# A change to a kernel

A Trainium2 kernel in raw Bass. Each change is traced through the code before it is run; then its result is given, and at the end why.

## The inputs

From the reference program:

~~~python
D_MODEL = 1024
BATCH = 1
SEQ = 512
DEPTH = 2
HEAD_DIM = 64
GM_GROUPS = 4
GM_CHUNK = 128
GM_WIDTH = GM_GROUPS * HEAD_DIM
DA_HEADS = 4
DA_QK_DIM = HEAD_DIM // 2
DA_V_DIM = HEAD_DIM
DA_QK_WIDTH = DA_HEADS * 2 * DA_QK_DIM
DA_WIDTH = DA_HEADS * DA_V_DIM
NSA_HEADS = 8
NSA_KV_GROUPS = 2
NSA_WIDTH = NSA_HEADS * HEAD_DIM
NSA_KV_WIDTH = NSA_KV_GROUPS * HEAD_DIM
CMP_LEN = 32
CMP_STRIDE = 16
CMP_HIDDEN = 256
SLC_LEN = 64
SLC_TOPK = 16
WIN = 512
FORCE_BONUS = 1000.0
Q_BLOCK = 128
SLC_Q_BLOCK = 64
D_FF = 2816
ROPE_THETA = 10000.0
EPS = 1e-6
N_MOD = 9
D_MIX = GM_WIDTH + DA_WIDTH + NSA_WIDTH
IN_WIDTHS = (GM_WIDTH, GM_WIDTH,
             DA_QK_WIDTH, DA_QK_WIDTH, DA_WIDTH,
             NSA_WIDTH, NSA_KV_WIDTH, NSA_KV_WIDTH, NSA_KV_WIDTH,
             NSA_KV_WIDTH, NSA_KV_WIDTH, NSA_KV_WIDTH, 3 * NSA_HEADS)
D_IN = 2 * GM_WIDTH + 2 * DA_QK_WIDTH + DA_WIDTH + NSA_WIDTH + 6 * NSA_KV_WIDTH + 3 * NSA_HEADS
DEPTH_2 = 1
D_MIX_2 = D_MODEL
def setup_inputs(seed=0):
    out = dict(first_inputs(seed))
    for name, value in second_inputs(seed + 1).items():
        if name != "x":
            out[name + "_2"] = value
    return out
def setup_inputs(seed=0):
    import zlib
    import numpy as np
    out = dict(_drawn_inputs(seed))
    spreads = {}
    factors = {'gm_ln_g': 5.217, 'da_lambda': 8.0, 'da_sub_g': 4.984, 'nsa_cmp_pe': 28.253}
    for name, (base, spread) in spreads.items():
        noise = np.random.default_rng([zlib.crc32(name.encode()), seed]).standard_normal(out[name].shape)
        drawn = base * np.exp(spread * noise) if base else spread * noise
        out[name] = __import__('jax').numpy.asarray(drawn.astype(out[name].dtype))
    for name, factor in factors.items():
        out[name] = (out[name] * factor).astype(out[name].dtype)
    return out
~~~

## The kernel

This version passes the check below. Parts that the changes do not touch are left out, as marked.

~~~python
import math
from contextlib import ExitStack
import numpy as np
import concourse.bass as bass
from concourse import mybir
F32 = mybir.dt.float32
U32 = mybir.dt.uint32
F32R = mybir.dt.float32r
BF16 = mybir.dt.bfloat16
ALU = mybir.AluOpType
ACT = mybir.ActivationFunctionType
X = mybir.AxisListType.X
P = 128
D = 1024
S = 512
# ... lines 16 to 30 left out
C_IDENT, C_ONES, C_BLK, C_MASK, C_ROTD, C_ROTN = 0, 128, 256, 384, 512, 640
# ... lines 32 to 58 left out
def semaphores(nc, ctx, names):
    sems = {}
    for n in names.split():
        n, _, many = n.partition("*")
# ... lines 63 to 65 left out
def clear(nc, sems):
    with nc.Block() as block:
        @block.sync
        def _(sp):
# ... lines 70 to 85 left out
def first_modulation(nc, T):
    ROWS = 8
    with ExitStack() as ctx:
# ... lines 89 to 94 left out
        with nc.Block() as block:
            @block.sync
            def _(sp):
                sp.dma_start(T.crow[:, :], T.d["c"]).then_inc(M["lc_c"], 16)
                for j in range(ROWS):
                    if j == 2:
                        sp.dma_start(T.xT[:, :, :], T.d["xT"]).then_inc(M["lc_x"], 16)
                    if j == 4:
                        sp.dma_start(T.const[:, :], T.d["const"]).then_inc(M["lc_const"], 16)
# ... lines 104 to 114 left out
            def _(act):
# ... lines 116 to 118 left out
                for k in range(KD):
                    if k >= 2:
                        act.wait_ge(M["n_sum"], k - 1)
                    nc.scalar.activation(sq[:, k % 2], T.xT[:, k], ACT.Square).then_inc(M["n_sq"], 1)
# ... lines 123 to 129 left out
            def _(pool):
# ... lines 131 to 135 left out
            def _(pe):
                pe.wait_ge(M["lc_const"], 16)
                for k in range(KD):
                    pe.wait_ge(M["n_sq"], k + 1)
                    nc.tensor.matmul(psN[:, :], T.const[:, C_ONES:C_ONES + P], sq[:, k % 2], start=k == 0,
                                     stop=k == KD - 1).then_inc(M["n_sum"], 1)
            @block.vector
            def _(dve):
# ... lines 144 to 162 left out
class Stream:
    def __init__(self, nc, T, M, first):
        self.nc, self.T, self.M, self.first = nc, T, M, first
# ... lines 166 to 200 left out
            mm = self.products(j, c, out, xh[k], xl[k], first and c == 0, last and c == kt - 1)
        mm.then_inc(self.M["w_mm"], 1)
    def times(self, pe, i, j, out, xh, xl):
        self.slices(pe, i, j, out, [xh[:, k] for k in range(KD)], [xl[:, k] for k in range(KD)], 0, KD, True, True, None)
    def pair(self, pe, out, xh, xl, x_split, n=0, done=0, order=range(KD)):
        pe.wait_ge(self.M["w_lo"], n + 4)
        for at, k in enumerate(order):
            pe.wait_ge(x_split, done + at + 1)
            for j in range(2):
# ... lines 210 to 215 stand in the diff
    def square(self, act, o, done):
        act.wait_ge(done, o + 1)
        if o >= 3:
            act.wait_ge(self.M["n_acc"], o - 2)
        out = self.acc if o == 0 else self.sq[:, o % 2]
        self.nc.scalar.activation(out, self.T.xT[:, o], ACT.Square).then_inc(self.M["n_sq"], 1)
    def add(self, pool, o):
        pool.wait_ge(self.M["n_sq"], o + 1)
        if o >= 2:
            pool.wait_ge(self.M["n_acc"], o - 1)
        self.nc.gpsimd.tensor_tensor(self.acc, self.acc, self.sq[:, o % 2], ALU.add).then_inc(self.M["n_acc"], 1)
    def total(self, pe):
        ones = self.T.const[:, C_ONES:C_ONES + P]
        pe.wait_ge(self.M["n_acc"], KD - 2)
        self.nc.tensor.matmul(self.ps, ones, self.acc, start=True, stop=False)
        pe.wait_ge(self.M["n_sq"], KD)
        self.nc.tensor.matmul(self.ps, ones, self.sq[:, (KD - 1) % 2], start=False, stop=True).then_inc(self.M["n_sum"], 1)
    def root(self, act):
        act.wait_ge(self.M["n_sum"], 1)
        self.nc.scalar.activation(self.T.rstd[:, :], self.ps, ACT.Sqrt, bias=self.T.eps[:, 0:1]).then_inc(self.M["n_root"], 1)
# ... lines 236 to 239 left out
def norm_split(nc, T, M, u, hi, lo, gain, shift, act=None, dve=None):
    slots = u.shape[1]
    for k in range(KD + 1):
# ... lines 243 to 245 left out
        if dve is not None:
            if k < KD:
                if slots == 2 and k >= 2:
                    dve.wait_ge(M["n_lo"], k - 1)
                nc.vector.scalar_tensor_tensor(u[:, k % slots], T.xT[:, k], gain[:, k:k + 1], T.rstd[:, :],
# ... lines 251 to 262 left out
def ffn(nc, T, layer, which):
# ... lines 264 to 273 left out
    with ExitStack() as ctx:
# ... lines 275 to 286 left out
        c3.enter_context(nc.sbuf_tensor("f_hold" + str(which), [P, 2 * (KF - KL), S], F32R))
# ... lines 288 to 296 left out
        ps = ctx.enter_context(nc.psum_tensor("f_ps" + str(which), [P, 4, S], F32))
        psD = ctx.enter_context(nc.psum_tensor("f_psD" + str(which), [P, 2, S], F32))
# ... lines 299 to 302 left out
        with nc.Block() as block:
            @block.sync
            def _(sp):
# ... lines 306 to 338 left out
            def _(pool):
# ... lines 340 to 350 left out
            def _(act):
                W.ahead(act=act)
                norm_split(*norm, act=act)
                def silu(i, g):
                    act.wait_ge(M["w_mm"], i * 4 + 2 * g + 5)
                    act.wait_ge(M["f_prod"], i * 2 + g + 1)
                    nc.scalar.activation(sg[:, g], ps[:, 2 * g], ACT.Silu).then_inc(M["f_silu"], 1)
# ... lines 358 to 364 left out
                if not which:
                    act.wait_ge(M["f_lam"], 1)
                    nc.scalar.activation(lt[:, 0:2], lt[:, 0:2], ACT.Exp).then_inc(M["f_exp"], 1)
                nc.scalar.activation(lt[:, 3:4], T.eps[:, 0:1], ACT.Sqrt).then_inc(M["f_pre"], 1)
                for o in range(KD):
                    for n in range(UP + 3 + 3 * o, UP + 6 + 3 * o):
                        W.round(act, n // 4, n % 4)
                    Q.square(act, o, M["f_res"])
                Q.root(act)
# ... lines 374 to 379 stand in the diff
                with pe.Fori(1, KF // 2) as i:
                    for j in range(4):
                        pe.wait_ge(M["f_prod"], i * 2 + j // 2 + 1)
                        W.times(pe, i, j, ps[:, j], hh, hl)
                for o in range(KD):
                    if o >= 2:
                        pe.wait_ge(M["f_res"], o - 1)
                    for c, (k0, kt) in enumerate(PIECES):
                        n = UP + 3 * o + c
                        hi = [ah[:, k] if k < KL else ahe[:, k - KL] for k in range(KF)]
                        lo = [al[:, k] if k < KL else ale[:, k - KL] for k in range(KF)]
# ... lines 391 to 396 stand in the diff
                norm_split(*norm, dve=dve)
                dve.sem_inc(M["m_dot"], 1)
                def gated(i, g, hi, lo):
                    dve.wait_ge(M["f_silu"], i * 2 + g + 1)
                    dve.wait_ge(M["w_mm"], i * 4 + 2 * g + 6)
                    nc.vector.tensor_tensor(a32[:, g], sg[:, g], ps[:, 2 * g + 1], ALU.mult).then_inc(M["f_prod"], 1)
                    dve.wait_ge(M["f_prod"], i * 2 + g + 3)
                    nc.vector.tensor_copy(hi, a32[:, g]).then_inc(M["f_ahi"], 1)
                    dve.wait_ge(M["f_ahi"], i * 2 + g + 1)
# ... lines 406 to 434 left out
                for o in range(KD):
                    for _ in range(split[o]):
# ... lines 437 to 441 left out
                    if o == 2 and not which:
                        dve.wait_ge(M["f_exp"], 1)
                        link(nc.vector.tensor_tensor(lt[:, 2:3], lt[:, 0:1], lt[:, 1:2], ALU.subtract))
                        link(nc.vector.tensor_tensor(T.lam[:, 0:1], lt[:, 2:3],
                                                     T.const[:, bass.ds(layer * 2 + C_LAM, 1)], ALU.add))
                        link(nc.vector.tensor_tensor(T.lam[:, 1:2], T.par[:, P_SUBG:P_SUBG + 1],
                                                     T.const[:, bass.ds(layer * 2 + C_LAM + 1, 1)], ALU.mult))
# ... lines 449 to 457 left out
                    x = T.xT[:, o]
                    nc.vector.scalar_tensor_tensor(x, psD[:, o % 2], gate[:, o:o + 1], x, ALU.mult,
# ... lines 460 to 464 left out
def proj_mix(nc, T, layer):
    with ExitStack() as ctx:
# ... lines 467 to 487 left out
        psZ = ctx.enter_context(nc.psum_tensor("p_psZ", [P, 2, S], F32))
        psT = ctx.enter_context(nc.psum_tensor("p_psT", [P, 2, S], F32))
# ... lines 490 to 502 left out
        with nc.Block() as block:
            @block.sync
            def _(sp):
# ... lines 506 to 523 left out
            def _(pool):
# ... lines 525 to 558 left out
            def _(act):
# ... lines 560 to 571 left out
                for s in range(ROPE0 + 1, PROJ_T + 1):
                    z = Z_ORDER[s - 1]
                    act.wait_ge(M["w_mm"], s + 4)
                    if z >= DQ:
                        scale = 32 ** -0.5 if DQ <= z < DK else 64 ** -0.5 if NQ <= z < NQ + 4 else 1.0
                        nc.scalar.activation(T.z[:, z], psZ[:, (s - 1) % 2], ACT.Copy, scale=scale).then_inc(M["z_act"], 1)
                    else:
                        nc.scalar.activation(T.z[:, z], psZ[:, (s - 1) % 2], ACT.Gelu_apprx_tanh).then_inc(M["z_act"], 1)
# ... lines 580 to 592 left out
            def _(pe):
                W.ahead(pe=pe)
                def rot(n):
# ... lines 596 to 600 left out
                    nc.tensor.matmul(psR[:, n % 2], T.const[:, r:r + P], T.z[:, z], start=True,
                                     stop=True).then_inc(M["r_rot"], 1)
                def tokens(t):
                    for c, (c0, cn) in enumerate(chunks):
                        if t:
                            pe.wait_ge(M["p_tout"], 2 * (t - 1) + c + 1)
                        for k in range(KD):
                            mm = nc.tensor.matmul(psT[:, c, 0:cn], h[:, k, t * P:(t + 1) * P],
                                                  wtok[:, k, c0:c0 + cn], start=k == 0, stop=k == KD - 1)
                        mm.then_inc(M["p_tmm"], 1)
                def compress(kv):
                    pe.wait_ge(M["c_w1"], 32)
                    pe.wait_ge(M["c_pe"], 16)
                    for a in range(2):
                        for l in range(16):
                            n = 16 * kv + l
                            w = w1a[:, n] if n < 24 else w1b[:, n - 24]
                            mm = nc.tensor.matmul(hidden[:, kv, a], w[:, a * P:(a + 1) * P],
                                                  blk[:, kv, l].rearrange("p g c -> p (g c)"),
                                                  start=kv == 0 and a == 0 and l == 0, stop=kv == 1 and a == 1 and l == 15,
                                                  skip_group_check=True)
                    mm.then_inc(M["c_mm1"], 1)
                def spatial():
                    pe.wait_ge(M["r_tri"], 1)
                    for t in range(TT):
                        pe.wait_ge(M["r_vn"], t + 1)
                        for g in range(4):
                            mm = nc.tensor.matmul(psT[64 * (g % 2):64 * (g % 2) + 64, g // 2, t * P:(t + 1) * P],
                                                  T.tok[:, t, TG + 64 * g:TG + 64 * g + 64], wsT[:, g],
                                                  start=True, stop=True)
                    mm.then_inc(M["r_sg"], 1)
                def second():
                    pe.wait_ge(M["c_silu"], 2)
                    for g in range(2):
                        for a in range(2):
                            nc.tensor.matmul(psK[:, g, 0:NC], w2d[:, a], hid[:, 0, a, g, 0:NC], start=a == 0, stop=a == 1)
                    for a in range(2):
# ... lines 638 to 643 stand in the diff
                    W.times(pe, s // 4, s % 4, psZ[:, s % 2], hh, hl)
                    if s == ROPE0 - 1:
                        pe.wait_ge(M["p_wt"], 16)
                        pe.wait_ge(M["n_h"], KD)
                        for t in range(TT):
                            tokens(t)
                    if s > ROPE0:
                        rot(s - ROPE0 - 1)
                    if s == 8:
# ... lines 653 to 657 left out
                    if s == 13:
                        pe.wait_ge(M["c_k"], 4)
                        nc.tensor.matmul(psK[:, 3, 0:NC], T.const[:, C_ROTN:C_ROTN + P], kr[:, :], start=True,
                                         stop=True).then_inc(M["c_rot"], 1)
            @block.vector
            def _(dve):
# ... lines 664 to 676 left out
                for s in range(ROPE0):
                    dve.wait_ge(M["w_mm"], s + 5)
                    nc.vector.tensor_copy(T.z[:, Z_ORDER[s]], psZ[:, s % 2]).then_inc(M["z_dve"], 1)
                nc.vector.memset(T.vcmp[:, :], 0.0).then_inc(M["c_zero"], 1)
                nc.vector.memset(T.kcmp[:, :], 0.0).then_inc(M["c_zero"], 1)
                nc.vector.tensor_copy(T.maskb[:, 0:P], T.const[:, C_IDENT:C_IDENT + P]).then_inc(M["c_zero"], 1)
                nc.vector.tensor_copy(T.maskb[:, P:2 * P], T.const[:, C_MASK:C_MASK + P]).then_inc(M["c_zero"], 1)
                for t in range(TT):
                    for c, (c0, cn) in enumerate(chunks):
                        dve.wait_ge(M["p_tmm"], 2 * t + c + 1)
                        nc.vector.tensor_copy(T.tok[:, t, c0:c0 + cn], psT[:, c, 0:cn]).then_inc(M["p_tout"], 1)
# ... lines 688 to 720 left out
                for n in range(1, ROPED):
                    rope(n)
                    if n == 4:
                        dve.wait_ge(M["r_sg"], 1)
                        for a in range(2):
                            b = T.par[:, P_BS + a * P:P_BS + (a + 1) * P]
                            nc.vector.tensor_tensor(T.y[:, a].rearrange("p (n t) -> p n t", n=TT),
                                                    psT[:, a].rearrange("p (n t) -> p n t", n=TT),
# ... lines 729 to 750 left out
                for a in range(2):
                    dve.wait_ge(M["z_act"], ROPED + a + 1)
                    dve.wait_ge(M["r_y"], a + 1)
                    nc.vector.tensor_tensor(T.y[:, a], T.z[:, GU + a], T.y[:, a], ALU.mult)
        clear(nc, M)
def soft_attention(nc, T):
    U = 2 * TT
    DA_TILES, NSA_TILES = 2, 4
    TILES = DA_TILES + NSA_TILES
# ... lines 760 to 765 stand in the diff
    def turns(g):
        return g if g <= G0 else G0 + 2 * (g - G0)
    with ExitStack() as ctx:
        M = semaphores(nc, ctx, "a_s a_nm a_e a_pr a_ch a_t a_te a_pv a_o "
                                "a_cs a_cm a_ce a_cp a_ct a_cte a_gate b_sq b_sum b_root b_wide b_mm b_y")
        sb = lambda n, s: ctx.enter_context(nc.sbuf_tensor(n, s, F32))
        pb = sb("a_p", [P, SLOTS, 2, S])
        PT = sb("a_pt", [P, 2, 2, 2, TT, P])
        nm = sb("a_nm", [P, SLOTS, 4])[:, :, 0:2]
        sm = sb("a_sm", [P, SLOTS, 4])[:, :, 0:2]
# ... lines 776 to 784 left out
        psS = ctx.enter_context(nc.psum_tensor("a_psS", [P, 2, 2, S], F32))
        psT = ctx.enter_context(nc.psum_tensor("a_psT", [P, 2, S], F32))
        psO = ctx.enter_context(nc.psum_tensor("a_psO", [P, S], F32))
        psC = ctx.enter_context(nc.psum_tensor("a_psC", [P, S], F32))
        ident = T.const[:, C_IDENT:C_IDENT + P]
        csv = cs[:, :, :, :].rearrange("p i r c -> p (i r) c")[:, :, 0:NC]
        SUM0 = 256
        with nc.Block() as block:
            @block.tensor
            def _(pe):
                def scores(g):
                    da, t, i, s = place(g)
                    n = P * (i + 1)
                    for h in range(2):
# ... lines 799 to 806 left out
                        nc.tensor.matmul(psS[:, g % 2, h, 0:n], lhs, rhs, start=True, stop=True,
                                         tile_position=(p0, 0))
                    for h in range(2):
                        mm = nc.tensor.matmul(psS[:, g % 2, h, i * P:n], T.maskb[:, 0:P], T.maskb[:, P:2 * P],
                                              start=False, stop=True, skip_group_check=True)
                        mm.then_inc(M["a_s"], 1)
                def turn_probs(g):
                    da, t, i, s = place(g)
                    for h in range(1 if da else 2):
                        n = turns(g) + h
                        pe.wait_ge(M["a_pr"], n + 1)
                        if n >= 2:
                            pe.wait_ge(M["a_te"], n - 1)
                        for k in range(i + 1):
                            mm = nc.tensor.transpose(psT[:, n % 2, k * P:(k + 1) * P],
                                                     pb[:, g % SLOTS, h, k * P:(k + 1) * P], ident)
                        mm.then_inc(M["a_t"], 1)
                def values(v):
                    da, t, i, _ = place(2 * v)
# ... lines 826 to 828 left out
                    for k in range(i + 1):
                        for b in range(1 if da else 2):
                            for r in range(2):
                                c = TD + t * P + 64 * r if da else (TVS, TVW)[b] + 64 * r
                                prob = PT[:, v % 2, r, 0, k] if da else PT[:, v % 2, b, r, k]
                                mm = nc.tensor.matmul(psO[64 * r:64 * r + 64, i * P:(i + 1) * P],
# ... lines 835 to 837 left out
                                                      skip_group_check=True)
                    if not da and i == TT - 1:
                        pe.wait_ge(M["a_cte"], t + 1)
                        mm = nc.tensor.matmul(psO[:, :], T.vcmp[:, :], ctp[:, :], start=False, stop=True,
                                              skip_group_check=True)
                    mm.then_inc(M["a_pv"], 1)
                def cmp_scores(t):
# ... lines 845 to 848 left out
                    for i in range(TT):
                        mm = nc.tensor.matmul(psC[:, 64 * i:64 * i + 64], T.z[:, NQ + t, i * P:(i + 1) * P],
                                              T.kcmp[:, :], start=True, stop=True)
                    mm.then_inc(M["a_cs"], 1)
                def cmp_turn(t):
# ... lines 854 to 856 left out
                    for i in range(TT):
                        mm = nc.tensor.transpose(psC[0:64, i * P:(i + 1) * P],
                                                 cs[:, i, :, :].rearrange("p r c -> p (r c)"), ident)
                    mm.then_inc(M["a_ct"], 1)
                def da_sums():
                    pe.wait_ge(M["b_sq"], DA_TILES)
                    for t in range(DA_TILES):
                        for i in range(TT):
                            at = SUM0 + 8 * t + 2 * i
                            mm = nc.tensor.matmul(psC[:, at:at + 2], sq[:, t, i * P:(i + 1) * P],
                                                  T.const[:, C_BLK:C_BLK + 65:64], start=True, stop=True)
                    mm.then_inc(M["b_sum"], 1)
                def da_spread(t):
                    pe.wait_ge(M["b_wide"], 1)
                    pe.wait_ge(M["a_cte"], t + 1)
                    for i in range(TT):
                        mm = nc.tensor.matmul(psC[:, i * P:(i + 1) * P],
                                              wide[:, 8 * t + 2 * i:8 * t + 2 * i + 2, :].rearrange("p r d -> p (r d)"),
                                              ident, start=True, stop=True)
                    mm.then_inc(M["b_mm"], 1)
                for g in range(G + 3):
                    t, u = g // U - DA_TILES, g % U
# ... lines 879 to 896 stand in the diff
                    da, t, i, s = place(g)
                    n = P * (i + 1)
                    if g >= SLOTS:
                        act.wait_ge(M["a_t"], turns(g - SLOTS + 1))
                    for h in range(2):
                        act.wait_ge(M["a_nm"], 2 * g + h + 1)
                        nc.scalar.activation(pb[:, g % SLOTS, h, 0:n], psS[:, g % 2, h, 0:n], ACT.Exp,
                                             bias=nm[:, g % SLOTS, h:h + 1], scale=1.0,
                                             accum_out=sm[:, g % SLOTS, h:h + 1]).then_inc(M["a_e"], 1)
                def take_turned(g):
# ... lines 907 to 910 left out
                    for h in range(1 if da else 2):
                        n = turns(g) + h
                        act.wait_ge(M["a_t"], n + 1)
                        nc.scalar.activation(PT[:, v % 2, s, h, 0:i + 1, :].rearrange("p k q -> p (k q)"),
                                             psT[:, n % 2, 0:(i + 1) * P], ACT.Copy).then_inc(M["a_te"], 1)
                for g in range(G + 2):
                    t, u = g // U - DA_TILES, g % U
                    nsa = 0 <= t < NSA_TILES
                    if g < G:
# ... lines 920 to 929 left out
                    if t == 0 and u == 6:
                        act.wait_ge(M["b_sum"], 1)
                        nc.scalar.activation(root[:, :], psC[:, SUM0:SUM0 + 16], ACT.Sqrt,
                                             bias=T.eps[:, 0:1]).then_inc(M["b_root"], 1)
            @block.vector
            def _(dve):
# ... lines 936 to 938 left out
                seen = T.const[:, C_CMUL:C_CMUL + TT * NC:NC]
                nc.vector.tensor_tensor(gates, gates, seen.unsqueeze(2).to_broadcast([P, TT, 8]),
                                        ALU.mult).then_inc(M["a_gate"], 1)
                def maxima(g):
                    da, t, i, s = place(g)
                    n = P * (i + 1)
                    for h in range(2):
                        dve.wait_ge(M["a_s"], 2 * g + h + 1)
                        nc.vector.tensor_reduce(nm[:, g % SLOTS, h:h + 1], psS[:, g % 2, h, 0:n], X, ALU.max,
# ... lines 948 to 966 left out
                def cmp_maxima(t):
# ... lines 968 to 972 left out
                    add = T.const[:, C_CADD:C_CADD + TT * NC].rearrange("p (i c) -> p i c", i=TT)
                    sc = psC[:, 0:64 * TT].rearrange("p (i r c) -> p i r c", i=TT, r=2)[:, :, :, 0:NC]
# ... lines 975 to 987 left out
                def cmp_copy(t):
                    dve.wait_ge(M["a_ct"], t + 1)
                    dve.wait_ge(M["a_pv"], TT * (t + DA_TILES))
                    nc.vector.tensor_copy(ctp[:, :], psC[0:64, :]).then_inc(M["a_cte"], 1)
# ... lines 992 to 1000 left out
                def da_out(t):
                    dve.wait_ge(M["b_mm"], t + 1)
                    nc.vector.scalar_tensor_tensor(T.y[:, 2 + t], oT[:, t], T.lam[:, 1:2], psC[:, :],
                                                   ALU.mult, ALU.mult).then_inc(M["b_y"], 1)
                for g in range(G + 1):
                    t, u = g // U - DA_TILES, g % U
                    nsa = 0 <= t < NSA_TILES
                    if g < G:
# ... lines 1009 to 1025 left out
def out_proj(nc, T, at):
    with ExitStack() as ctx:
# ... lines 1028 to 1034 left out
        ps = ctx.enter_context(nc.psum_tensor("o_ps", [P, 4, S], F32))
        psN = ctx.enter_context(nc.psum_tensor("o_psN", [P, S], F32))
        Q = Sums(nc, T, M, acc[:, :], sq, psN[:, :])
        with nc.Block() as block:
            @block.sync
            def _(sp):
# ... lines 1041 to 1046 left out
            def _(act):
# ... lines 1048 to 1059 left out
            def _(pool):
                W.ahead(pool=pool)
                W.rest(pool, 0, 3)
                for o in range(KD):
                    n = o + 4
                    if n < OUT_T + 3:
                        W.rest(pool, n // 4, n % 4)
                    if 1 <= o < KD - 1:
                        Q.add(pool, o)
# ... lines 1069 to 1080 stand in the diff
                for o in range(KD):
                    dve.wait_ge(M["w_mm"], o + 5)
                    xt = T.xT[:, o]
                    nc.vector.scalar_tensor_tensor(xt, ps[:, o % 4], T.mod[:, o + 40:o + 41], xt, ALU.mult,
                                                   ALU.add).then_inc(M["o_res"], 1)
                Q.rstd(dve)
        clear(nc, M)
Z_TILES = ("G0", "G1", "A0", "A1", "Q0", "K0", "PI0", "PI1", "Q1", "K1", "CH0", "CH1", "GC0", "GC1", "GB0", "GB1")
BY_DVE = ("A0", "A1", "GC0", "GC1", "GB0", "GB1")
MIX_T = 16 + KD
def second_mix(nc, T):
# ... lines 1092 to 1109 left out
    with ExitStack() as ctx:
# ... lines 1111 to 1136 left out
        psZ = ctx.enter_context(nc.psum_tensor("m_psZ", [P, 2, S], F32))
        psS = ctx.enter_context(nc.psum_tensor("k_psS", [P, 2, S], F32))
        psT = ctx.enter_context(nc.psum_tensor("k_psT", [P, 2, S], F32))
        psO = ctx.enter_context(nc.psum_tensor("k_psO", [P, S], F32))
        psD = ctx.enter_context(nc.psum_tensor("v_psD", [P, S], F32))
# ... lines 1142 to 1146 left out
        ident = T.const[:, C_IDENT:C_IDENT + P]
        ones = T.const[:, C_ONES:C_ONES + P]
        c256 = T.const[:, C_BLK256:C_BLK256 + P]
        outs = [psZ[:, 0], psZ[:, 1], psS[:, 0], psS[:, 1]]
        def bank(name):
            return psZ[:, uses.index(name) % 2]
# ... lines 1153 to 1158 left out
        with nc.Block() as block:
            @block.sync
            def _(sp):
# ... lines 1162 to 1171 left out
            def _(pe):
                W.ahead(pe=pe)
                def scores(un):
                    hd, t, r, i, _ = place(un)
# ... lines 1176 to 1179 left out
                    nc.tensor.matmul(psS[:, un % 2, 0:widths[i]], qk[rows, 2 * t, i * P:(i + 1) * P],
                                     qk[rows, 2 * t + 1, 0:widths[i]], start=True, stop=True)
                    pe.wait_ge(M["k_c"], 2)
                    nc.tensor.matmul(psS[:, un % 2, i * P:widths[i]], maskb[:, 0:P], maskb[:, P:2 * P], start=False,
                                     stop=True, skip_group_check=True).then_inc(M["k_s"], 1)
                def turn(un):
# ... lines 1186 to 1189 left out
                    for k in range(i + 1):
                        mm = nc.tensor.transpose(psT[:, un % 2, k * P:(k + 1) * P],
                                                 take[:, hd % 2, starts[i] + k * P:starts[i] + (k + 1) * P], ident)
                    mm.then_inc(M["k_t"], 1)
                def values(hd):
# ... lines 1195 to 1200 left out
                    for k in range(TT):
                        c = P * t + HD * r
                        mm = nc.tensor.matmul(psO[rows, k * P:S], tok[:, k, c:c + HD], PT[:, k, k * P:S],
                                              start=k == 0, stop=k == TT - 1, skip_group_check=True)
                    mm.then_inc(M["k_pv"], 1)
                def taps(a):
# ... lines 1207 to 1210 left out
                    for tap in range(TAPS, W31):
                        pe.wait_ge(M["v_diag"], a * (W31 - TAPS) + tap - TAPS + 1)
                        mm = nc.tensor.matmul(psD[:, :], diag[:, a, tap - TAPS],
                                              u[:, a, PADA - 30 + tap:PADA - 30 + tap + S],
                                              start=tap == TAPS, stop=tap == W31 - 1)
                    mm.then_inc(M["v_dmm"], 1)
                def pools(a):
                    pe.wait_ge(M["v_w"], 16)
                    pe.wait_ge(M["v_dc"], a + 2)
                    pe.wait_ge(M["v_pool"], 4)
                    for r in (0, 64):
                        mm = nc.tensor.matmul(psD[r:r + 64, :], pw[r:r + 64, a], pooled[r:r + 64, a],
                                              start=True, stop=True)
# ... lines 1224 to 1229 stand in the diff
                        wait_taken(pe, uses[at - 2])
                        W.times(pe, s // 4, s % 4, bank(Z_TILES[s]), xh, xl)
                    if TOK0 <= s < TOK0 + TT:
                        t = s - TOK0
                        wait_taken(pe, uses[uses.index(f"V{t}") - 2])
                        pe.wait_ge(M["p_wt"], 16)
                        for k in range(KD):
                            mm = nc.tensor.matmul(bank(f"V{t}")[:, 0:256], T.xT[:, k, t * P:(t + 1) * P], wt[:, k, :],
                                                  start=k == 0, stop=k == KD - 1)
# ... lines 1239 to 1249 left out
                    if s == 14:
                        pe.wait_ge(M["v_conv"], 2 * TAPS + 2)
                        pe.wait_ge(M["v_dc"], 4)
                        for a in range(2):
                            mm = nc.tensor.matmul(psD[:, :], c256, h[:, a], start=a == 0, stop=a == 1)
                        mm.then_inc(M["v_mu"], 1)
                    if s == NZ2:
                        pe.wait_ge(M["v_sq"], 2)
                        for a in range(2):
                            mm = nc.tensor.matmul(psD[:, :], c256, sg[:, a], start=a == 0, stop=a == 1)
# ... lines 1260 to 1263 left out
                W.pair(pe, psZ, xh, xl, M["x_lo"], NZ2, KD, ORDER)
                pe.wait_ge(M["k_sig"], 2 * U)
                for o in range(2, KD):
                    if o >= 4:
                        pe.wait_ge(M["o_res"], o - 3)
                    n = NZ2 + o
                    W.times(pe, n // 4, n % 4, outs[o % 4], xh, xl)
                pe.wait_ge(M["v_root"], 1)
                pe.wait_ge(M["n_acc"], KD - 2)
                nc.tensor.matmul(psD[:, :], ones, acc, start=True, stop=False)
                pe.wait_ge(M["o_res"], KD)
                nc.tensor.matmul(psD[:, :], ones, T.xT[:, KD - 1], start=False, stop=True).then_inc(M["l_mu"], 1)
# ... lines 1276 to 1281 stand in the diff
                def taken_from(name, out, func=ACT.Copy):
                    if name[0] == "V":
                        act.wait_ge(M["v_tmm"], int(name[1]) + 1)
                        src = bank(name)[:, 0:256]
                    else:
                        act.wait_ge(M["w_mm"], Z_TILES.index(name) + 5)
                        src = bank(name)
                    nc.scalar.activation(out, src, func).then_inc(M["z_act"], 1)
                def odds(un):
                    hd, t, r, i, cols = place(un)
# ... lines 1292 to 1294 left out
                    for out, sign in ((stay, -scale), (take, scale)):
                        nc.scalar.activation(out[:, hd % 2, cols], psS[:, un % 2, 0:widths[i]], ACT.Sigmoid,
                                             scale=sign).then_inc(M["k_sig"], 1)
                def take_turned(un):
                    hd, t, r, i, _ = place(un)
# ... lines 1300 to 1302 left out
                    nc.scalar.activation(PT[:, 0:i + 1, i * P:(i + 1) * P],
                                         psT[:, un % 2, 0:(i + 1) * P].rearrange("p (k q) -> p k q", q=P),
                                         ACT.Copy).then_inc(M["k_te"], 1)
                def diags(lo, hi):
                    for n in range(lo, hi):
                        a, tap = divmod(n, W31 - TAPS)
                        w = q1[:, Q_CAW + 31 * a + TAPS + tap:Q_CAW + 31 * a + TAPS + tap + 1]
                        nc.scalar.activation(diag[:, a, tap], ident, ACT.Copy, scale=w).then_inc(M["v_diag"], 1)
                def high(k):
                    nc.scalar.activation(xh[:, k], y[:, k], ACT.Copy).then_inc(M["x_hi"], 1)
                for k in range(KD):
                    act.wait_ge(M["x_f"], k + 1)
                    nc.scalar.activation(xh[:, k], T.xT[:, k], ACT.Copy).then_inc(M["x_hi"], 1)
                W.round(act, 0, 3)
                diags(0, 2 * (W31 - TAPS))
                for s in range(2, NZ2 + 1):
                    if s == 2:
                        taken_from("G0", sg[:, 0], ACT.Sigmoid)
# ... lines 1321 to 1336 left out
                    if s in (6, 8):
                        a = (s - 6) // 2
                        act.wait_ge(M["v_dmm"], a + 1)
                        nc.scalar.activation(sg[:, a], psD[:, :], ACT.Copy).then_inc(M["v_dc"], 1)
                    if s in (13, 14):
                        a = s - 13
                        act.wait_ge(M["v_dmm"], a + 3)
                        nc.scalar.activation(y[:, 2 + a], psD[:, :], ACT.Copy,
# ... lines 1345 to 1359 left out
                nc.scalar.activation(T.rstd[:, :], psD[:, :], ACT.Sqrt, bias=T.eps[:, 1:2]).then_inc(M["v_root"], 1)
# ... lines 1361 to 1370 left out
                for k in range(KD):
# ... lines 1372 to 1374 left out
                    nc.scalar.activation(sg[:, k % 2], T.xT[:, k], ACT.Square).then_inc(M["l_sq"], 1)
                act.wait_ge(M["l_sum"], KD)
                nc.scalar.activation(T.rstd[:, :], psT[:, 0], ACT.Sqrt, bias=T.eps[:, 1:2]).then_inc(M["l_root"], 1)
            @block.gpsimd
            def _(pool):
# ... lines 1380 to 1401 left out
                for o in range(KD):
# ... lines 1403 to 1405 left out
                    if 1 <= o < KD - 1:
# ... lines 1407 to 1409 left out
                        nc.gpsimd.tensor_tensor(acc, acc if o >= 2 else T.xT[:, 0], T.xT[:, o],
                                                ALU.add).then_inc(M["n_acc"], 1)
            @block.vector
            def _(dve):
# ... lines 1414 to 1433 left out
                for k in range(KD + 1):
                    if k < KD:
                        nc.vector.scalar_tensor_tensor(T.xT[:, k], T.xT[:, k], q1[:, Q_FG + k:Q_FG + k + 1],
                                                       T.rstd[:, :], ALU.mult, ALU.mult).then_inc(M["x_f"], 1)
                    if k:
                        dve.wait_ge(M["x_hi"], k)
                        nc.vector.tensor_tensor(xl[:, k - 1], T.xT[:, k - 1], xh[:, k - 1].bitcast(F32),
                                                ALU.subtract).then_inc(M["x_lo"], 1)
                nc.vector.tensor_copy(maskb[:, 0:P], ident).then_inc(M["k_c"], 1)
                nc.vector.tensor_scalar(maskb[:, P:2 * P], T.const[:, C_STRICT:C_STRICT + P], 1.0, -NEG, ALU.subtract,
# ... lines 1444 to 1446 left out
                for s in range(3, NZ2 + 1):
                    if s in (3, 4):
                        a = s - 3
                        wait_taken(dve, f"G{a}")
# ... lines 1451 to 1483 left out
                    if s == 11:
# ... lines 1485 to 1487 left out
                        for n, rows, a in parts:
                            inv = T.const[rows, C_INVC + 16 * a:C_INVC + 16 * a + 16]
# ... lines 1490 to 1511 left out
                    if s == 15:
                        dve.wait_ge(M["v_mu"], 1)
                        for a in range(2):
                            nc.vector.tensor_tensor(h[:, a], h[:, a], psD[:, :], ALU.subtract).then_inc(M["v_cen"], 1)
# ... lines 1516 to 1526 left out
                for o in range(KD):
                    dve.wait_ge(M["w_mm"], NZ2 + o + 5)
                    xt = T.xT[:, o]
                    nc.vector.scalar_tensor_tensor(xt, xt, ALPHA, outs[o % 4], ALU.mult, ALU.add).then_inc(M["o_res"], 1)
                dve.wait_ge(M["l_mu"], 1)
                for k in range(KD):
                    nc.vector.tensor_tensor(T.xT[:, k], T.xT[:, k], psD[:, :], ALU.subtract).then_inc(M["l_cen"], 1)
# ... lines 1534 to 1536 left out
def choose(nc, T, B, link, dve, M, n):
# ... lines 1538 to 1552 left out
    iota = T.const[:, C_IOTA:C_IOTA + TOP].unsqueeze(1).to_broadcast(full)
# ... lines 1554 to 1571 left out
def peer(nc, T):
# ... lines 1573 to 1583 left out
    with ExitStack() as ctx:
# ... lines 1585 to 1594 left out
        spare = T.xT[:, :, :].rearrange("p (s k) t -> p s (k t)", k=4)
# ... lines 1596 to 1607 left out
        psS = ctx.enter_context(nc.psum_tensor("e_psS", [P, 2, S], F32))
        psX = psF[:, 1]
        ident = T.const[:, C_IDENT:C_IDENT + P]
        def landed(eng, j):
            eng.wait_ge(M["g_uv"][slot_of[j]], 16 * turn_of[j] + 16)
        with nc.Block() as block:
            @block.sync
            def _(sp):
# ... lines 1616 to 1627 left out
            def _(pool):
# ... lines 1629 to 1656 left out
            def _(pe):
                W.ahead(pe=pe)
                def scores(n):
# ... lines 1660 to 1665 left out
                    for t in range(TT):
                        mm = nc.tensor.matmul(psS[:, n % 2, t * P:(t + 1) * P], q[:, n % 2, t * P:(t + 1) * P],
                                              keys[:, n], start=True, stop=True)
                    mm.then_inc(M["e_sc"], 1)
                def turn(n):
# ... lines 1671 to 1674 left out
                    for k in range(4):
                        mm = nc.tensor.transpose(psX[:, half, k * P:(k + 1) * P],
                                                 T.xT[:, 4 * half + k, t * P:(t + 1) * P], ident)
# ... lines 1678 to 1681 left out
                def own_row(t):
# ... lines 1683 to 1685 left out
                    for c in range(2):
                        nc.tensor.matmul(psF[:, t % 2, c], aid[:, :], xtok[:, t, c * S:(c + 1) * S], start=True,
                                         stop=False, skip_group_check=True)
                def experts(s):
                    j0, size = sets[s]
                    for k in range(size):
                        j = j0 + k
                        t = j // (PH * TOP)
                        if j % (PH * TOP) == 0:
                            own_row(t)
                        landed(pe, j)
                        pe.wait_ge(M["g_diag"], j + 1)
                        for c in range(2):
                            mm = nc.tensor.matmul(psF[:, t % 2, c], diag[:, s % 4, k],
# ... lines 1700 to 1705 stand in the diff
                turn(1)
                scores(0)
                scores(1)
                for n in range(2, NQ2 + 1):
                    if n < NQ2:
                        query(n)
                    if n >= 3:
                        scores(n - 1)
                    if n < SLOT0:
# ... lines 1715 to 1721 left out
            def _(act):
# ... lines 1723 to 1728 left out
                def keep(n):
                    act.wait_ge(M["e_top"], n + 1)
                    nc.scalar.activation(scores_kept[:, n], psS[:, n % 2, 2 * P:4 * P], ACT.Copy).then_inc(M["e_sv"], 1)
# ... lines 1732 to 1738 left out
                def weights(s):
# ... lines 1740 to 1746 left out
                    for k in range(size):
                        nc.scalar.activation(diag[:, s % 4, k], ident, ACT.Copy,
                                             scale=wgt[:, s % 4, k:k + 1]).then_inc(M["g_diag"], 1)
                for k in range(KD):
                    act.wait_ge(M["x_t"], k + 1)
                    nc.scalar.activation(T.xT[:, k], tmp[:, k % 2], ACT.Identity,
# ... lines 1753 to 1755 left out
                    nc.scalar.activation(xh[:, k], T.xT[:, k], ACT.Copy).then_inc(M["x_hi"], 1)
# ... lines 1757 to 1790 left out
            def _(dve):
# ... lines 1792 to 1808 left out
                def fresh(n):
                    dve.wait_ge(M["e_sc"], n + 1)
                    best(n, (0, 1), [psS[:, n % 2, t * P:(t + 1) * P] for t in range(2)])
# ... lines 1812 to 1853 left out
                for k in range(KD + 1):
                    if k < KD:
                        if k >= 2:
                            dve.wait_ge(M["x_n"], k - 1)
                        nc.vector.tensor_tensor(tmp[:, k % 2], T.xT[:, k], T.rstd[:, :], ALU.mult).then_inc(M["x_t"], 1)
                    if k:
                        dve.wait_ge(M["x_hi"], k)
                        nc.vector.tensor_tensor(xl[:, k - 1], T.xT[:, k - 1], xh[:, k - 1].bitcast(F32),
                                                ALU.subtract).then_inc(M["x_lo"], 1)
                nc.vector.tensor_scalar(aid[:, :], ident, ALPHA, None, ALU.mult).then_inc(M["g_al"], 1)
# ... lines 1864 to 1887 left out
def build(nc, d):
    T = Tensors()
    T.d = d
    with ExitStack() as ctx:
        sb = lambda n, s: ctx.enter_context(nc.sbuf_tensor(n, s, F32))
        T.const = sb("const", [P, C_ALL])
        T.xT = sb("xT", [P, KD, S])
        T.q1 = sb("q1", [P, Q_ALL])
        T.eps = sb("eps", [P, 16])
        T.zero = sb("zero", [P, P])
# ... lines 1898 to 1935 left out
        T.low = sb("g_low", [P, 5, 2 * D])
        sb("g_hold", [P, S + TT * D + 4096 + SLOTS_OWN * 2 * D + 2048 + 2048 + 1024 + 3072 + 256 + 128 + small])
        T.top = sb("g_top", [P, 4, 2 * D])
# ... lines 1939 to 1942 left out
        T.crow = s1("crow", [P, D])
        T.par = s1("par", [P, P_ALL])
        T.mod = s1("mod", [P, 80])
        T.gain = s1("gain", [P, 32])
        T.raw = s1("raw", [P, 112])
        T.lam = s1("lam", [P, 16])
# ... lines 1949 to 1964 left out
def constants():
# ... lines 1966 to 1968 left out
    c[:, C_IDENT:C_IDENT + P] = np.eye(P)
# ... lines 1970 to 2006 left out
def layouts(i):
    a = {}
    c = np.ascontiguousarray
    a["const"], a["rope"] = constants()
    a["xT"] = c(i["x"][0].T.reshape(KD, P, S).transpose(1, 0, 2))
# ... lines 2012 to 2086 left out
~~~

## The check

Each version is built for the chip and then run in the instruction-level simulator with its race detector on. The run must end, and the outputs must be finite and agree with the reference within bounds. A version can fail by a data race, a semaphore race, a deadlock, NaN or inf, wrong values, a read of memory that it has not written, or a refusal by the build. The simulator fills memory that was never written with NaN and refuses most reads of bytes that still belong to an earlier tile.

## Change 1, to the kernel above

~~~diff
--- before.py
+++ after.py
@@ -210,6 +210,10 @@
                 mm = self.products(n + j, k, out[:, j], xh[:, k], xl[:, k], at == 0, at == KD - 1)
                 if at == KD - 1:
                     mm.then_inc(self.M["w_mm"], 1)
+def keep_busy(nc, T, pe, out, n, width=S):
+    for _ in range(n):
+        nc.tensor.matmul(out[:, 0:width], T.const[:, C_IDENT:C_IDENT + P], T.const[:, 0:width], start=True, stop=True,
+                         skip_group_check=True)
 class Sums:
     def __init__(self, nc, T, M, acc, sq, ps):
         self.nc, self.T, self.M, self.acc, self.sq, self.ps = nc, T, M, acc, sq, ps
@@ -374,6 +378,7 @@
             @block.tensor
             def _(pe):
                 W.ahead(pe=pe)
+                keep_busy(nc, T, pe, ps[:, 3], 2)
                 W.pair(pe, ps, hh, hl, M["n_lo"])
                 for j in (2, 3):
                     W.times(pe, 0, j, ps[:, j], hh, hl)
@@ -391,6 +396,7 @@
                         W.slices(pe, n // 4, n % 4, psD[:, o % 2], hi, lo, k0, kt, c == 0, c == 2,
                                  M["f_act"] if o == 0 else None)
                 Q.total(pe)
+                keep_busy(nc, T, pe, psD[:, 0], 4)
             @block.vector
             def _(dve):
                 dve.sem_inc(M["f_prod"], 2)
@@ -638,6 +644,7 @@
                         mm = nc.tensor.matmul(psK[0:64, 2, 0:HD], hid[:, 1, a].rearrange("p g c -> p (g c)"), w2[:, 1, a],
                                               start=a == 0, stop=a == 1)
                     mm.then_inc(M["c_mm2"], 1)
+                keep_busy(nc, T, pe, psZ[:, 1], 2)
                 W.pair(pe, psZ, hh, hl, M["n_lo"])
                 for s in range(2, PROJ_T):
                     bank_free(pe, s)
@@ -760,6 +767,7 @@
     G0 = DA_TILES * U
     G = TILES * U
     SLOTS = 4
+    FILL = (6, 4, 3, 2)
     def place(g):
         t, u = divmod(g, U)
         return t < DA_TILES, (t if t < DA_TILES else t - DA_TILES), u // 2, u % 2
@@ -879,18 +887,21 @@
                     nsa = 0 <= t < NSA_TILES
                     if g < G:
                         scores(g)
+                    if g < G0:
+                        keep_busy(nc, T, pe, psC, FILL[u // 2], P)
                     if nsa and u == 1 and 1 <= t <= DA_TILES:
                         da_spread(t - 1)
                     if nsa and u == 3:
                         cmp_scores(t)
+                    if 2 <= g < G + 2:
+                        turn_probs(g - 2)
                     if t == 0 and u == 5:
                         da_sums()
-                    if 2 <= g < G + 2:
-                        turn_probs(g - 2)
                     if nsa and u == 7:
                         cmp_turn(t)
                     if g >= 4 and g % 2 == 0:
                         values((g - 4) // 2)
+                keep_busy(nc, T, pe, psS[:, 0, 0], 2)
             @block.scalar
             def _(act):
                 def exps(g):
@@ -1069,12 +1080,14 @@
             @block.tensor
             def _(pe):
                 W.ahead(pe=pe)
+                keep_busy(nc, T, pe, ps[:, 3], 1)
                 W.pair(pe, ps, yh, yl, M["x_lo"])
                 for n in range(2, OUT_T):
                     if n >= 4:
                         pe.wait_ge(M["o_res"], n - 3)
                     W.times(pe, n // 4, n % 4, ps[:, n % 4], yh, yl)
                 Q.total(pe)
+                keep_busy(nc, T, pe, ps[:, 0], 4)
             @block.vector
             def _(dve):
                 split(nc, M, T.y, yh, yl, dve)
@@ -1224,6 +1237,7 @@
                     mm.then_inc(M["v_dmm"], 1)
                 for s in range(NZ2 + 1):
                     if s == 0:
+                        keep_busy(nc, T, pe, psZ[:, 1], 2)
                         W.pair(pe, psZ, xh, xl, M["x_lo"])
                     if 2 <= s < NZ2:
                         at = uses.index(Z_TILES[s])
@@ -1276,6 +1290,7 @@
                 for k in range(KD):
                     pe.wait_ge(M["l_sq"], k + 1)
                     nc.tensor.matmul(psT[:, 0], ones, sg[:, k % 2], start=k == 0, stop=k == KD - 1).then_inc(M["l_sum"], 1)
+                keep_busy(nc, T, pe, psT[:, 1], 4)
             @block.scalar
             def _(act):
                 W.ahead(act=act)
@@ -1700,6 +1715,8 @@
                                                   slots[slot_of[j]][:, D + c * S:D + (c + 1) * S], start=False,
                                                   stop=j % (PH * TOP) == PH * TOP - 1, skip_group_check=True)
                         mm.then_inc(M["g_mm"], 1)
+                for n in range(3):
+                    nc.tensor.matmul(psS[:, 1], ident, T.const[:, 0:S], start=True, stop=True)
                 W.pair(pe, psQ, xh, xl, M["x_lo"])
                 pe.wait_ge(M["g_al"], 1)
                 turn(0)
~~~

### Trace

1. The hunks in order.
- `keep_busy`: n fp32 matmuls, C_IDENT against `T.const[:, 0:width]`, into `out[:, 0:width]`, start and stop set, no increment.
- `ffn`: two into `ps[:, 3]` before `W.pair`; four into `psD[:, 0]` after `Q.total`.
- `proj_mix`: two into `psZ[:, 1]` before `W.pair`.
- `soft_attention`: new tuple `FILL`; 128-column fills of `psC` while g < G0; `da_sums` moved behind `turn_probs(g - 2)`; two into `psS[:, 0, 0]` after the loop.
- `out_proj`: one into `ps[:, 3]` before `W.pair`; four into `ps[:, 0]` after `Q.total`.
- `second_mix`: two into `psZ[:, 1]` at s == 0; four into `psT[:, 1]` at the end.
- `peer`: three into `psS[:, 1]` before `W.pair`.

2. Legality of the helper. The stationary operand is 128 x 128 fp32 and the moving one 128 x 512 fp32; the output is 512 fp32 values, exactly one 2 KiB bank, the limit the Trainium skill's PSUM page gives. `total` already multiplies fp32 `T.const` by an fp32 tile, and `C_IDENT` is 0, so both slices lie inside `T.const`, whose named columns reach past 640. `width=S` uses the global 512. Each `out` is a two-dimensional view: `ps[:, 3]`, `psS[:, 0, 0]` and the handle `psC` all take `[:, 0:width]`. No new space is allocated.

3. Who writes the operands? `sp.dma_start(T.const[:, :], T.d["const"])` fills the whole tensor in `first_modulation`, and PE waits `lc_const` for 16 there, on the same queue, before any later phase. No printed line writes `T.const` afterwards. The reads are therefore of written bytes, and the fills need no wait of their own on the SBUF side.

4. Fills at the head of a block. In `ffn`, could `ps[:, 3]` hold something live? The next PE work is `pair` into banks 0 and 1 and then `W.times(pe, 0, j, ps[:, j], ...)` for j = 2, 3. Bank 3's first reader is `gated` with i = 0, g = 1, after `w_mm` reaches 8 counting the preload, an increment on a later matmul. The skill's TensorE page says matmuls start and complete in program order, so the fill has landed by then. The real group at j = 3 begins with its `first` flag, so the bits the fill set are cleared. Nothing waits on a fill, so no count shifts.

5. The same question for the others. `proj_mix`: `psZ[:, 1]` is overwritten by `pair` with j = 1, start when `at == 0`; `psZ` readers wait for `w_mm` s + 5 or s + 4. `second_mix`: `psZ[:, 1]`, likewise the first user is `pair`. `out_proj`: `ps[:, 3]` is first used at n = 3, read after `w_mm` is 8. `peer`: `psS[:, 1]` is first used by `scores(1)`, read after `e_sc` reaches 2. Earlier users of the same physical banks sit in earlier Blocks; how a Block ends is not printed, though `clear`, itself a separate Block, relies on that boundary.

6. Tail of `ffn`. `psD[:, 0]` last serves o = 6, bank 6 % 2 = 0, read by the DVE update with `psD[:, o % 2]`. Is that read finished when the fills begin? `Q.total` has `pe.wait_ge(self.M["n_sq"], KD)`, and `square(7)` has `act.wait_ge(done, o + 1)`, with `done` = `f_res`, so value 8. All eight DVE updates are complete. The remaining danger is `Q.root`, which reads `self.ps` after `n_sum`, concurrently with the fills. Which bank `Q` got in `ffn` is in lines 299 to 302, left out. If it were `psD[:, 0]` the sum would be overwritten; no printed line shows that, and `psD` and `ps` are distinct tensors.

7. Tail of `out_proj`. `Q` is built on `psN[:, :]`, apart from `ps`. `ps[:, 0]` last holds o = 4, read by DVE before `o_res` 5. PE itself waited only for `o_res` 4 at n = 7, which would not cover it. `Q.total` then waits for `n_sq` 8; the `square` call in `act` is left out, but square o reads `T.xT[:, o]`, which that DVE update produces with `o_res`. The eighth square hence follows `o_res` 8, which closes the gap left by the n = 7 wait.

8. Tail of `second_mix`. The sums go to `psT[:, 0]`, and `T.rstd` is taken from `psT[:, 0]`; the fills go to `psT[:, 1]`, another bank. That bank's last reader is ACT's `take_turned` on odd units. PE has waited `l_sq` for 8, and those squares come later on ACT, whose queue the skill calls strict FIFO; `l_root` reads only bank 0. The accesses are disjoint or ordered.

9. `soft_attention`, `psC` fills. U = 8, G0 = 16, G = 48. For g = 0, u = 0: six fills; g = 7: `FILL[3]` = 2; g = 15: two; u // 2 never passes 3. When does anyone else use `psC`? `cmp_scores` runs first at t = 0, u = 3, g = 19; `da_sums` at g = 21; `da_spread(0)` at t = 1, u = 1, g = 25. All DVE and ACT reads of `psC` follow `a_cs`, `b_sum`, `a_ct` or `b_mm`, which come from matmuls after g = 15. So the bank belongs to PE alone throughout the fills. `cmp_scores` writes columns 0 to 255 with start set and every later write starts anew, apart from no accumulation at all in this bank; `psO`, which does accumulate, is a separate tensor and bank.

10. The moved `da_sums`. At g = 21 it now follows `turn_probs(19)`. There, turns(19) = 22, so n = 22, 23 need `a_pr` 23, 24 and `a_te` 21, 22. Could these need `b_sum`? ACT waits for `b_sum` at its own g = 22. `a_te` 22 is h = 1 of `take_turned(18)`. ACT's loop runs to G + 1 = 49, so its last turn is 47 if it trails by two, which puts unit 18 at g = 20, ahead of that wait; the calling line is left out. The pre-change order also had `turn_probs(19)` ahead of everything at g = 22, and `da_sums` itself waits only on `b_sq`, from values up to v = 7, issued at g = 18. No cycle appears.

11. Does the move open a bank conflict? The write of columns 256 to 271 only becomes later, behind additional waits on `a_pr`, and `cmp_turn(0)` still comes at g = 23, behind both. The order among `psC` writers is unchanged: `cmp_scores(0)`, `da_sums`, `cmp_turn(0)`. ACT's read of `SUM0` still follows `b_sum`.

12. Final fills into `psS[:, 0, 0]`. Its last readers are `maxima(46)` and `exps(46)` with h = 0. `exps` waits `a_nm` after the maxima, and `turn_probs(46)` at g = 48 waits `a_pr` for the rows that `exps(46)` wrote. PE has passed that wait before the loop ends. Nothing reads the bank afterwards in the block.

13. Weighing. Every fill lands in a bank that is either not yet used in its block or whose last reader is behind a wait PE has already passed; each later reader waits for a later matmul. No semaphore count changes, and the move only delays `da_sums`. The riskiest new access is the four fills of `psD[:, 0]` in `ffn`, closed for the DVE reads by `pe.wait_ge(self.M["n_sq"], KD)`; the one unseen point is the bank `Q` uses there. The forecast is a pass.

Verdict before the run: it passes the check (chance of passing: 88 in 100).

### Result

The version passed the check.

## Why change 1 passed

A near version failed with a data race:

~~~text
RaceCondition: Single-core race (core 0)
READ(xT) without proper synchronization with prior op WRITE(xT) which is DVE instruction #1645, but this READ is only synchronized with DVE instructions through #1644.
Prior Instruction I-9153 : DVE TensorScalarPtr out=[dt.float32@xT_set:[[4096, 128], [1, 512]]] in=[dt.float32@xT_set:[[4096, 128], [1, 512]], dt.float32@q1_set+92:[[112, 128], [1, 1]], dt.float32@rstd_set:[[512, 128], [1, 512]]] op0=AluOpType.mult reverse0=False op1=AluOpType.mult reverse1=False apply_transpose=False is_tensor_scalar_addr=False is_scalar_tensor_tensor=True is_tensor_tensor_scan=False negate_second_output=False  update:S[x_f]++1
[cut]
~~~

From that version to this one:

~~~diff
--- before.py
+++ after.py
@@ -213,5 +213,5 @@
 def keep_busy(nc, T, pe, out, n, width=S):
     for _ in range(n):
-        nc.tensor.matmul(out[:, 0:width], T.const[:, C_IDENT:C_IDENT + P], T.xT[:, 0, 0:width], start=True, stop=True,
+        nc.tensor.matmul(out[:, 0:width], T.const[:, C_IDENT:C_IDENT + P], T.const[:, 0:width], start=True, stop=True,
                          skip_group_check=True)
 class Sums:
~~~

The easiest place to break is `second_mix`. At s == 0, `keep_busy(nc, T, pe, psZ[:, 1], 2)` stands in front of `W.pair(pe, psZ, xh, xl, M["x_lo"])`, so the printed PE code has no wait on this phase's DVE work before the fill. DVE is meanwhile rewriting `T.xT[:, k]` in place with `Q_FG`, `T.rstd` and `.then_inc(M["x_f"], 1)`.

The helper stays right because its moving operand is `T.const[:, 0:width]`. That tensor is filled by DMA, PE waits `lc_const` for 16 in `first_modulation`, and no printed line writes it later.

The near version read `T.xT[:, 0, 0:width]` instead. Its message names a DVE write of `xT` at offset 0 with inputs `q1_set+92` and `rstd_set` and `update:S[x_f]++1`: that in-place write at k = 0. The read was ordered only through #1644, one short of #1645. The reading instruction is cut off; it is likely the first `second_mix` fill.

The rule, from the message and the code: a dummy matmul's operand is a real read, and needs an order after its last writer even if the product is discarded. The destinations also hold: later users restart each bank, and earlier readers lie behind waits PE has passed or in earlier Blocks.

The trace in hindsight. Step 3 decided the case: it found the one writer of `T.const`, the PE wait on `lc_const`, and no later write in the printed lines, which is exactly the property the near version lost. Step 13 ranked the `psD[:, 0]` fills as riskiest; the near run shows the operand was the tighter point. Several steps rested on left-out lines: step 5 on how a Block ends, step 6 on the bank given to `Q` in `ffn`, step 7 on the `square` call in `out_proj`, step 10 on ACT trailing by two. The pass settles these doubts for the simulator's check only; a chip run is not run.

To carry over. When dummy matmuls are placed ahead of a phase's first wait, check the operands as real reads in every phase that calls the helper: an operand written once and already waited for is safe, one rewritten in place there needs an order between the read and that write. Then check each destination bank's last reader and next start.
